# A change to a kernel

A Trainium2 kernel in raw Bass. Each change is traced through the code before it is run; then its result is given, and at the end why.

## The inputs

From the reference program:

~~~python
D_MODEL = 1024
BATCH = 1
SEQ = 256
DEPTH = 2
N_MIXERS = 2
N_RET_LAYERS = (DEPTH + 1) // 2
N_CONV_LAYERS = DEPTH // 2
RET_HEADS = D_MODEL // 256
RET_QK_DIM = D_MODEL // RET_HEADS
RET_V_DIM = 2 * D_MODEL // RET_HEADS
RET_CHUNK = 128
ROPE_BASE = 10000.0
CONV_WIDTH = 31
FF_DIM = 7 * D_MODEL // 2
N_EXPERTS = 8
TOP_K = 2
EPS = 1e-6
kernel_name = "hybrid_retention_conformer_moe"
_drawn_inputs = setup_inputs
def setup_inputs(seed: int = 0) -> dict:
    key = jax.random.key(seed)
    ks = jax.random.split(key, 20)
    f32 = jnp.float32
    D, F, E = D_MODEL, FF_DIM, N_EXPERTS
    ret_in = 2 * RET_HEADS * RET_QK_DIM + 2 * RET_HEADS * RET_V_DIM
    ret_v = RET_HEADS * RET_V_DIM
    def nrm(k, shape, fan_in):
        return jax.random.normal(k, shape, f32) * (fan_in ** -0.5)
    def gain(k, shape):
        return 1.0 + 0.02 * jax.random.normal(k, shape, f32)
    def bias(k, shape):
        return 0.02 * jax.random.normal(k, shape, f32)
    return {
        "x": jax.random.normal(ks[0], (BATCH, SEQ, D), f32),
        "positions": jnp.broadcast_to(jnp.arange(SEQ, dtype=jnp.int32)[None, :], (BATCH, SEQ)),
        "norm_mix_g": gain(ks[1], (DEPTH, D)),
        "norm_ffn_g": gain(ks[2], (DEPTH, D)),
        "final_norm_g": gain(ks[3], (D,)),
        "ret_w_in": nrm(ks[4], (N_RET_LAYERS, D, ret_in), D),
        "ret_w_out": nrm(ks[5], (N_RET_LAYERS, ret_v, D), ret_v),
        "conv_w_pw1": nrm(ks[6], (N_CONV_LAYERS, D, 2 * D), D),
        "conv_b_pw1": bias(ks[7], (N_CONV_LAYERS, 2 * D)),
        "conv_w_dw": nrm(ks[8], (N_CONV_LAYERS, CONV_WIDTH, D), CONV_WIDTH),
        "conv_b_dw": bias(ks[9], (N_CONV_LAYERS, D)),
        "conv_ln_g": gain(ks[10], (N_CONV_LAYERS, D)),
        "conv_ln_b": bias(ks[11], (N_CONV_LAYERS, D)),
        "conv_w_pw2": nrm(ks[12], (N_CONV_LAYERS, D, D), D),
        "conv_b_pw2": bias(ks[13], (N_CONV_LAYERS, D)),
        "ffn_w_gu": nrm(ks[14], (N_RET_LAYERS, D, 2 * F), D),
        "ffn_w_down": nrm(ks[15], (N_RET_LAYERS, F, D), F),
        "moe_w_router": nrm(ks[16], (N_CONV_LAYERS, D, E), D),
        "moe_w_gu": nrm(ks[17], (N_CONV_LAYERS, E, D, 2 * F), D),
        "moe_w_down": nrm(ks[18], (N_CONV_LAYERS, E, F, D), F),
    }
def setup_inputs(seed=0):
    import zlib
    import numpy as np
    out = dict(_drawn_inputs(seed))
    spreads = {}
    factors = {'final_norm_g': 9.07,
     'conv_b_pw1': 3.942,
     'conv_ln_g': 2.844,
     'conv_ln_b': 6.661,
     'conv_b_pw2': 4.827}
    for name, (base, spread) in spreads.items():
        noise = np.random.default_rng([zlib.crc32(name.encode()), seed]).standard_normal(out[name].shape)
        drawn = base * np.exp(spread * noise) if base else spread * noise
        out[name] = __import__('jax').numpy.asarray(drawn.astype(out[name].dtype))
    for name, factor in factors.items():
        out[name] = (out[name] * factor).astype(out[name].dtype)
    return out
~~~

## The kernel

This version passes the check below. Parts that the changes do not touch are left out, as marked.

~~~python
import numpy as np
import concourse.bass as bass
from concourse import mybir
from contextlib import ExitStack
SEQ, D, P = 256, 1024, 128
TILES = SEQ // P
HEADS, DQK, DV = 4, 256, 512
FF, NE = 3584, 8
TAPS = 31
EPS = 1e-6
BANK = 512
DC = D // P
RAW, SPLIT = 6, 3
BLK = 2048
STEPS = FF // BANK
STEP_BLOCKS = 6
B_OUT = 2 * (6 * D // BANK)
B_FFN = B_OUT + 2 * D // 256
B_PW1 = B_FFN + STEPS * STEP_BLOCKS
# ... lines 20 to 30 stand in the diff
S_MAIN = STEPS + SOLO * STEPS
MIXED = 8
ROUND = STEPS + 2
def trunk(nc, x, positions, norm_mix_g, norm_ffn_g, final_norm_g, ret_w_in, ret_w_out, conv_w_pw1,
          conv_b_pw1, conv_w_dw, conv_b_dw, conv_ln_g, conv_ln_b, conv_w_pw2, conv_b_pw2, ffn_w_gu,
          ffn_w_down, moe_w_router, moe_w_gu, moe_w_down, c_mats, c_freq, c_decay, c_route, out):
# ... lines 37 to 39 left out
    with ctx:
        ctx.enter_context(nc.allow_non_contiguous_dma(reason="small vectors"))
        cursor = [(nc.sbuf_base + 63) // 64 * 64]
        def at(name, shape, dt, where=None):
            size = int(np.prod(shape[1:])) * 4
            off = cursor[0] if where is None else where
            if where is None:
                cursor[0] += (size + 63) // 64 * 64
            assert off + size <= nc.sbuf_usable_end, (name, off + size)
            return nc.alloc_sbuf_tensor_at(name, shape, dt, offset=off)
# ... lines 50 to 53 left out
        z_at = cursor[0]
        z = at("z", [P, TILES, D], f32)
        xt_at = cursor[0]
        xx = at("xx", [P, DC, TILES, 2 * P], f32r)
        xh, xl, xmix = xx[:, :, :, 0:P], xx[:, :, :, P:2 * P], xx[:, :, :, HALF:HALF + P]
        gains_at = cursor[0]
        gains = at("gains", [P, 2, D], f32)
        mats = at("mats", [P, 6, P], f32)
        ident, earlier, ones, iota, fold, share = (mats[:, i, :] for i in range(6))
        small = at("small", [48, P], f32)
        smallT = at("smallT", [P, 48], f32)
# ... lines 65 to 70 stand in the diff
        mhalf = at("mhalf", [P, 8], f32)
        stage_at = cursor[0]
        o_at = stage_at
        one_row = at("one_row", [1, P], f32, o_at)
        qk = at("qk", [P, 2, TILES, D], f32, o_at)
        o = at("o", [P, HEADS, TILES, DV], f32, o_at)
        qT = at("qT", [P, 2 * HEADS, SEQ], f32, xt_at)
        kT = at("kT", [P, 2 * HEADS, SEQ], f32, xt_at + 8192)
        oTl = at("oTl", [P, 16, SEQ], f32r, xt_at)
        v_at = o_at + 16384
        v = at("v", [P, HEADS, TILES, DV], f32, v_at)
        oTh = at("oTh", [P, 16, SEQ], f32r, v_at)
# ... lines 83 to 95 left out
        hT = at("hT", [P, 4, TILES, 2 * P], f32r, stage_at)
        hTh, hTl, hTmix = hT[:, :, :, 0:P], hT[:, :, :, P:2 * P], hT[:, :, :, HALF:HALF + P]
        sgate = at("sgate", [P, TILES, BANK], f32, stage_at + 8192)
        hid = at("hid", [P, TILES, BANK], f32, stage_at + 12288)
        gate_in, up_in = sgate[:, 0, :], hid[:, 0, :]
        gateT = sgate[:, 1, 0:2 * P].rearrange("p (c n) -> p c n", c=4)
        hidT = hid[:, 1, 0:2 * P].rearrange("p (c n) -> p c n", c=4)
# ... lines 103 to 114 stand in the diff
        hT32 = at("hT32", [P, DC, SEQ], f32, conv_at + 16384)
        m_at = conv_at + 24576
        yh = at("yh", [P, 2, D], f32r, m_at)
        yl = at("yl", [P, 2, D], f32r, m_at + 8192)
        spare = [at("spare0", [P, BLK], f32, m_at), at("spare1", [P, BLK], f32, conv_at + 8192),
                 at("spare2", [P, BLK], f32, m_at + 8192), at("spare3", [P, BLK], f32, conv_at + 16384)]
        ring = raw + spare
        onehot = at("onehot", [P, TILES, 2 * P], f32r, m_at + 16384)
        onehotT = at("onehotT", [P, 2, SEQ], f32r, m_at + 18432)
        identr = at("identr", [P, P], f32r, m_at + 20480)
        wr = at("wr", [P, DC, NE], f32, m_at + 20992)
# ... lines 126 to 130 left out
        lgT = at("lgT", [NE, SEQ], f32, m_at + 21632)
# ... lines 132 to 139 left out
        z_rows = nc.dram_tensor("z_rows", (SEQ + 1, D), f32, kind="Internal").ap()
        table = nc.dram_tensor("slot_table", (2 * NE * P, 1), f32, kind="Internal").ap()
        by_slot = table.rearrange("(p n) o -> p (n o)", p=P)
        xg = at("xg", [P, 4, D], f32, conv_at)
# ... lines 144 to 165 left out
        bank = [ctx.enter_context(nc.psum_tensor(f"bank{i}", [P, BANK], f32)) for i in range(8)]
        def sem(name):
            return ctx.enter_context(nc.semaphore(name))
# ... lines 169 to 172 left out
        pe_done = sem("pe_done")
        whi_read = sem("whi_read")
        L = {n: sem(f"ld_{n}") for n in ("x0", "x1", "pos", "gain0", "gain1", "gain2", "gain3", "gain4", "mats", "ident",
# ... lines 176 to 182 left out
        z_done = sem("z_done")
# ... lines 184 to 205 left out
        hid_done = sem("hid_done")
        hT_ps = sem("hT_ps")
        hTh_done = sem("hTh_done")
        hTl_done = sem("hTl_done")
        small_ps = sem("small_ps")
# ... lines 211 to 217 stand in the diff
        pad_set = sem("pad_set")
        y_done = sem("y_done")
        mu_ps = sem("mu_ps")
        yc_done = sem("yc_done")
        sq_done = sem("sq_done")
# ... lines 223 to 290 left out
        scat_ps = sem("scat_ps")
        dve_seq = sem("dve_seq")
        act_seq = sem("act_seq")
        out_done = sem("out_done")
        QKT = [6, 7, 0, 1, 2, 3, 4, 5]
# ... lines 296 to 306 stand in the diff
        SCAT_LAST = [bank[0], bank[2], bank[4], bank[5]]
        SIDE_BANKS = [bank[1], bank[3]]
        SIDE_DOWN = [[bank[6], bank[7]], [bank[1], bank[3]]]
        SCAT_SIDE = [bank[6], bank[7], bank[1], bank[3]]
        SIDE_ROWS = [b[:, :].rearrange("p (c t n) -> p c t n", c=2, t=2) for b in SCAT_SIDE]
# ... lines 312 to 319 left out
        def landings(block, six=0):
            place = home(block, six)
            split_in_two = sum(home(b) == place for b in range(B_PW1, min(B_PW2, block + 1)))
            if isinstance(six, int) and block < B_MOE + MOE_BLOCKS:
                return sum(home(b) == place for b in range(block + 1)) + split_in_two
            count = block // RAW + 1 + split_in_two
            if block >= B_MOE:
                first = range(B_MOE, B_MOE + MOE_BLOCKS)
                count += sum(home(b) == place for b in first) - sum(b % RAW == place for b in first)
# ... lines 329 to 331 left out
        def steps_of(part):
            each = (STEPS - 1) // PARTS
            return range(part * each, (part + 1) * each)
# ... lines 335 to 351 left out
        def _(sp):
            for t in range(TILES):
                sp.dma_start(res[:, t, :], x[0, t * P:(t + 1) * P, :]).then_inc(L[f"x{t}"], 16)
# ... lines 355 to 372 left out
            for n in range(12):
                for half in range(2):
                    load(2 * n + half, cols(ret_w_in[0], half, n * BANK))
                if n == 0:
                    sp.dma_start(posi[:, :], positions[0].rearrange("(t p) -> p t", p=P)).then_inc(L["pos"], 16)
                    sp.dma_start(freq[:, :], c_freq.partition_broadcast(P)).then_inc(L["freq"], 16)
                    for i, w in enumerate((conv_b_dw, conv_ln_g, conv_ln_b)):
                        sp.dma_start(small[i * DC:(i + 1) * DC, :], w[0].rearrange("(c p) -> c p", p=P)).then_inc(L["small"], 16)
                    sp.dma_start(small[3 * DC:5 * DC, :], conv_b_pw1[0].rearrange("(c p) -> c p", p=P)).then_inc(L["small"], 16)
                    sp.dma_start(small[5 * DC:6 * DC, :], norm_ffn_g[1].rearrange("(c p) -> c p", p=P)).then_inc(L["small"], 16)
                    sp.dma_start(wdw[:, :, :], conv_w_dw[0].rearrange("k (c p) -> (k c) p", p=P)
                                 .rearrange("(a r) p -> r a p", a=2)).then_inc(L["wdw"], 16)
# ... lines 385 to 463 left out
            for t in range(TILES):
                for h in range(2):
                    sp.wait_ge(z_done, 16 + 2 * t + h + 1)
                    cols = slice(h * BANK, (h + 1) * BANK)
# ... lines 468 to 470 left out
        def _(pool):
# ... lines 472 to 479 left out
            root(0)
            for h in range(HEADS):
                pool.wait_ge(gr_var, h + 1)
                nc.gpsimd.tensor_tensor(gr[:, 1, 2 * h:2 * h + 2], gr[:, 0, 2 * h:2 * h + 2], mhalf[:, 0:2],
                                        ALU.pow).then_inc(gr_rstd, 1)
# ... lines 485 to 490 stand in the diff
            nc.gpsimd.memset(rk[:, 5, 0, :], 0.0).then_inc(moe_set, 1)
            nc.gpsimd.memset(fill[:, :], float(SEQ)).then_inc(fill_set, 1)
            nc.gpsimd.memset(tot[:, 0:1], 0.0).then_inc(yh_done, 2)
            nc.gpsimd.memset(tot[:, 1:2], 0.0).then_inc(yl_done, 2)
            nc.gpsimd.memset(tot[:, 2:3], 0.0).then_inc(scat_ps, 2)
# ... lines 496 to 499 left out
            def build_onehot(dst, place):
                for h in range(2):
                    for n in range(2 * TILES):
                        at_ = n % 2 * P + h * HALF
                        last = nc.gpsimd.tensor_scalar(dst[:, n // 2, at_:at_ + HALF], iota[:, h * HALF:(h + 1) * HALF],
# ... lines 505 to 507 left out
            def own(ins):
                seq[0] += 1
                ins.then_inc(pool_seq, 1)
                pool.wait_ge(pool_seq, seq[0])
            pool.wait_ge(fill_set, 1)
            nc.gpsimd.dma_start(by_slot, fill[:, :]).then_inc(table_set, 16)
            nc.gpsimd.dma_start(z_rows[SEQ:SEQ + 1, :].rearrange("o (a n) -> (o a) n", a=2),
# ... lines 515 to 553 left out
            for h in range(2):
                nc.gpsimd.dma_start(flat[1][h * HALF:(h + 1) * HALF, :], by_slot[0:HALF, :]).then_inc(table_read, 16)
# ... lines 556 to 584 left out
        def _(act):
            seq = [0]
            def own(ins):
                seq[0] += 1
                ins.then_inc(act_seq, 1)
                act.wait_ge(act_seq, seq[0])
            act.dma_start(mats[:, 0, :], c_mats[:, 0, :]).then_inc(L["ident"], 16)
            act.dma_start(gains[0:1, 0, :], norm_mix_g[0:1, :]).then_inc(L["gain0"], 16)
            act.dma_start(mats[:, 1:6, :], c_mats[:, 1:6, :]).then_inc(L["mats"], 16)
            def squares(k, tiles=range(TILES)):
                for t in tiles:
                    if k == 0:
                        act.wait_ge(L[f"x{t}"], 16)
# ... lines 598 to 602 left out
            def hi(base, six=0):
                base, six = absolute(base, six)
                place = home(base, six)
                act.wait_ge(landed_in[place], 16 * landings(base, six) + 16 * six)
                if base >= SPLIT:
                    act.wait_ge(whi_read, base - SPLIT + 1 + 6 * six)
                    act.wait_ge(lo_done, base - SPLIT + 1 + 6 * six)
                nc.scalar.activation(whi[base % SPLIT][:, :], ring[place][:, :], ACT.Copy).then_inc(hi_done, 1)
            def xh_evac(k, tiles=range(TILES)):
                for t in tiles:
                    for q in range(2):
                        act.wait_ge(zT_done, 4 * k + 2 * t + q + 1)
                        nc.scalar.activation(xh[:, 4 * q:4 * q + 4, t, :],
                                             bank[2 * t + q][:, :].rearrange("p (c n) -> p c n", c=4),
                                             ACT.Copy).then_inc(xh_done, 1)
# ... lines 618 to 621 left out
            act.dma_start(gains[:, 1, :], norm_ffn_g[0].partition_broadcast(P)).then_inc(L["gain1"], 16)
            act.dma_start(decay[:, :, :], c_decay).then_inc(L["decay"], 16)
            hi(1)
            def vg(n):
                act.wait_ge(pe_done, 2 * n + 2)
# ... lines 627 to 632 left out
            for n in range(1, 12):
                hi(2 * n)
                hi(2 * n + 1)
                if n == 1:
                    act.wait_ge(small_ps, 1)
                    nc.scalar.activation(smallT[:, :], bank[4][:, 256:304], ACT.Copy).then_inc(small_sb, 1)
                    nc.scalar.activation(wdwT[:, :], bank[4][:, 0:248], ACT.Copy).then_inc(small_sb, 1)
# ... lines 640 to 647 left out
            for h in range(HEADS):
                act.wait_ge(qkT_done, 2 * h + 1)
                nc.scalar.activation(qT[:, 2 * h:2 * h + 2, :], bank[QKT[2 * h]][:, :].rearrange("p (c n) -> p c n", c=2),
                                     ACT.Copy).then_inc(qTc, 1)
            def gate(h):
                for t in range(TILES):
                    act.wait_ge(o_free, 2 * h + t + 1)
                    act.wait_ge(gr_rstd, h + 1)
                    nc.scalar.activation(o[:, h, t, :], o[:, h, t, :], ACT.Copy,
                                         scale=gr[:, 1, 2 * h + t:2 * h + t + 1]).then_inc(gated, 1)
            def oTh_evac(h):
                for t in range(TILES):
                    act.wait_ge(oT_ps, 2 * h + t + 1)
                    nc.scalar.activation(oTh[:, 4 * h:4 * h + 4, t * P:(t + 1) * P],
                                         bank[6 + t][:, :].rearrange("p (c n) -> p c n", c=4), ACT.Copy).then_inc(oTh_done, 1)
# ... lines 663 to 677 left out
            act.wait_ge(z_done, 4)
            act.dma_start(gains[:, 0, :], norm_mix_g[1].partition_broadcast(P)).then_inc(L["gain2"], 16)
# ... lines 680 to 683 left out
            act.dma_start(gains[:, 1, :], norm_ffn_g[1].partition_broadcast(P)).then_inc(L["gain3"], 16)
            def silu(s, before, tiles, scaled=False):
                act.wait_ge(pe_done, before)
# ... lines 687 to 695 left out
            def hTh_evac(s, tiles):
                act.wait_ge(hT_ps, 2 * s)
                for t in range(tiles):
                    last = nc.scalar.activation(hTh[:, :, t, :],
                                                bank[2 + t][:, :].rearrange("p (c n) -> p c n", c=4), ACT.Copy)
# ... lines 701 to 710 left out
            hi(B_FFN + 2)
            hi(B_FFN + 3)
            hi(B_FFN + 4)
            silu(None, B_FFN + 2, TILES, True)
            hi(B_FFN + 5)
            hTh_evac(1, TILES)
            hi(B_FFN + 6)
            hi(B_FFN + 7)
            hi(B_FFN + 8)
            silu(1, B_FFN + 6, TILES, True)
            hi(B_FFN + 9)
            with act.Fori(0, STEPS - 2) as i:
                step(B_FFN + 10, i + 2, i)
# ... lines 724 to 775 stand in the diff
                nc.scalar.activation(sq[:, c, :], y[:, c, :], ACT.Square).then_inc(sq_done, 1)
            for t in range(TILES):
                act.wait_ge(lnr_done, 1)
                nc.scalar.activation(diag[:, t, :], ident, ACT.Copy, scale=lnv[:, 1, t:t + 1]).then_inc(lnd_done, 1)
            for c in range(DC):
                act.wait_ge(yn_done, c + 1)
                own(nc.scalar.activation(y[:, c, :], y[:, c, :], ACT.Silu, bias=smallT[:, 2 * DC + c:2 * DC + c + 1],
                                         scale=smallT[:, DC + c:DC + c + 1]))
                nc.scalar.activation(xh[:, c, :, :], y[:, c, :].rearrange("p (t n) -> p t n", t=TILES), ACT.Copy).then_inc(vh_done, 1)
            hi(B_PW2 + 3)
            hi(B_MOE)
            hi(B_MOE + 1)
            for t in range(TILES):
# ... lines 789 to 791 left out
                nc.scalar.activation(hT32[:, 0:4, t * P:(t + 1) * P],
                                     bank[2 * t][:, :].rearrange("p (c n) -> p c n", c=4), ACT.Copy).then_inc(hT32_done, 1)
            squares(3, (1,))
            for t in range(TILES):
                act.wait_ge(lgT_ps, t + 1)
                nc.scalar.activation(lgT[:, t * P:(t + 1) * P], bank[4 + t][0:NE, 0:P], ACT.Copy).then_inc(lgT_done, 1)
            for t in range(TILES):
                act.wait_ge(z_done, 12 + 2 * t + 2)
                act.wait_ge(rstd_done, 6 + t + 1)
                nc.scalar.activation(z[:, t, :], z[:, t, :], ACT.Copy, scale=rstd[:, t:t + 1]).then_inc(zn_done, 1)
            hi(B_MOE + 2)
            nc.scalar.activation(identr[:, :], ident, ACT.Copy).then_inc(identr_done, 1)
            act.wait_ge(lg_max, 1)
            nc.scalar.activation(rk[:, 0, :, :], rk[:, 7, :, :], ACT.Exp).then_inc(ex_done, 1)
            nc.scalar.activation(warm[:, 0:1], smallT[:, 0:1], ACT.Silu)
# ... lines 807 to 809 left out
            def xh_gathered(e, banks=bank):
                for q in range(2):
                    act.wait_ge(gather_ps, 2 * e + q + 1)
                    nc.scalar.activation(xh[:, 4 * q:4 * q + 4, 0, :], banks[q][:, :].rearrange("p (c n) -> p c n", c=4),
                                         ACT.Copy).then_inc(xeh_done, 1)
# ... lines 815 to 820 left out
            def ohT_evac(e, tiles):
                act.wait_ge(ohT_ps, e + 1)
                nc.scalar.activation(onehotT[:, 0:tiles, :],
                                     bank[6][:, 0:tiles * SEQ].rearrange("p (s n) -> p s n", s=tiles),
                                     ACT.Copy).then_inc(ohT_done, 1)
            def y_hi(used):
                act.wait_ge(pe_done, used)
                for n in range(2):
                    nc.scalar.activation(yh[:, 0, n * BANK:(n + 1) * BANK], DOWN[0][n][:, :], ACT.Copy).then_inc(yh_done, 1)
            def y_hi2(used):
                act.wait_ge(pe_done, used)
# ... lines 832 to 860 left out
            def gate_out(s, before):
                act.wait_ge(pe_done, before)
                act.wait_ge(hid_done, 2 * s)
                act.wait_ge(hT_ps, 2 * s)
                nc.scalar.activation(gate_in, bank[0][:, :], ACT.Copy).then_inc(silu_done, 1)
            def up_out(before):
                act.wait_ge(pe_done, before)
                nc.scalar.activation(up_in, bank[2][:, :], ACT.Copy).then_inc(hid_done, 1)
# ... lines 869 to 872 left out
            def hidT_hi(s):
                act.wait_ge(hid_done, 2 * s)
                nc.scalar.activation(hT[:, :, 0, HALF:P], hidT, ACT.Copy).then_inc(hTh_done, 1)
# ... lines 876 to 901 left out
            def side_gates_out(before):
                act.wait_ge(pe_done, before)
                nc.scalar.activation(side_hid[:, 1, :], SIDE_BANKS[1][:, :], ACT.Copy).then_inc(gate1_out, 1)
# ... lines 905 to 914 left out
            def hidden_hi(s, kind):
                if kind == FEW:
                    act.wait_ge(hid_done, hids(s))
                    nc.scalar.activation(hT[:, :, 0, HALF:P], hidT, ACT.Copy).then_inc(hTh_done, 1)
                else:
                    hTh_evac(s, 1)
            def gates(s, before, kind):
                act.wait_ge(pe_done, before)
                act.wait_ge(hid_done, hids(s))
                if kind == FEW:
                    act.wait_ge(hT_ps, 2 * s)
                    nc.scalar.activation(gate_in, bank[0][:, :], ACT.Copy).then_inc(silu_done, 1)
                else:
                    nc.scalar.activation(sgate[:, 0, :], bank[0][:, :], ACT.Silu).then_inc(silu_done, 3)
            def ups(s, before, kind):
                if kind == FEW:
                    up_out(before)
                    act.wait_ge(hT_ps, 2 * s + 1)
                    nc.scalar.activation(gate_sum, halves_of(bank[0])[0], ACT.Copy).then_inc(silu_done, 1)
# ... lines 934 to 939 left out
            def turned(s, kind):
                if kind == FEW:
# ... lines 942 to 944 left out
                    nc.scalar.activation(up_sum, halves_of(bank[2])[0], ACT.Copy).then_inc(hid_done, 1)
# ... lines 946 to 986 left out
            def side_y_hi():
                act.wait_ge(side_done, 1)
                act.wait_ge(tile1_free, 2 * MAINS)
                for n in range(2):
                    nc.scalar.activation(yh[:, 0, n * BANK:(n + 1) * BANK], SIDE_DOWN[0][n][:, :], ACT.Copy).then_inc(yh_done, 1)
                nc.scalar.activation(yh[:, 1, :], acc[:, :], ACT.Copy).then_inc(side_yh_done, 1)
# ... lines 993 to 1001 left out
            def main_onehotT_out(i):
                act.wait_ge(ohT_ps, i + SOLO + 1)
                nc.scalar.activation(onehotT[:, 0, :], bank[3][:, 0:SEQ], ACT.Copy).then_inc(ohT_done, 1)
# ... lines 1005 to 1072 left out
            nc.scalar.activation(onehotT[:, 0, :], bank[5][:, 0:SEQ], ACT.Copy).then_inc(ohT_done, 1)
            act.wait_ge(side_ohT_ps, 1)
            nc.scalar.activation(side_onehotT[:, :, :], bank[4][:, :].rearrange("p (s n) -> p s n", s=2),
                                 ACT.Copy).then_inc(side_ohT_done, 1)
            act.wait_ge(side_gather_ps, 1)
            for q in range(4):
                for t, xb in enumerate((xb0, xb1)):
                    nc.scalar.activation(xb[:, 2 * q:2 * q + 2, 0:P], SIDE_ROWS[q][:, :, t, :],
                                         ACT.Copy).then_inc(side_xh_done, 1)
# ... lines 1082 to 1104 left out
            act.wait_ge(pe_done, B_MOE + MOE_BLOCKS * NE)
            for n in range(2):
                nc.scalar.activation(last_yh[:, n * BANK:(n + 1) * BANK], DOWN[0][n][:, :], ACT.Copy).then_inc(yh_done, 1)
            squares(4)
        @block.vector
        def _(dve):
            seq = [0]
            def own(ins):
                seq[0] += 1
                ins.then_inc(dve_seq, 1)
                dve.wait_ge(dve_seq, seq[0])
            def lo(base, six=0):
                base, six = absolute(base, six)
                dve.wait_ge(hi_done, base + 1 + 6 * six)
                if base >= SPLIT:
                    dve.wait_ge(pe_done, base - SPLIT + 1 + 6 * six)
# ... lines 1121 to 1125 left out
            def normalise(k, t, halves=(0, 1)):
                dve.wait_ge(L[f"gain{k}"], 16)
                dve.wait_ge(rstd_done, 2 * k + t + 1)
                for h in halves:
                    cols = slice(h * BANK, (h + 1) * BANK)
                    nc.vector.scalar_tensor_tensor(z[:, t, cols], res[:, t, cols], rstd[:, t:t + 1],
                                                   gains[:, k % 2, cols], ALU.mult, ALU.mult).then_inc(z_done, 1)
# ... lines 1133 to 1146 left out
            def normalise_first(t):
                dve.wait_ge(gain_ps, 1)
                dve.wait_ge(rstd_done, t + 1)
                for h in range(2):
                    cols = slice(h * BANK, (h + 1) * BANK)
                    nc.vector.scalar_tensor_tensor(z[:, t, cols], res[:, t, cols], rstd[:, t:t + 1],
                                                   bank[4 + h][:, :], ALU.mult, ALU.mult).then_inc(z_done, 1)
# ... lines 1154 to 1161 left out
            dve.wait_ge(L["pos"], 16)
            dve.wait_ge(L["freq"], 16)
# ... lines 1164 to 1182 left out
            def rope(n):
                dve.wait_ge(pe_done, 2 * n + 2)
# ... lines 1185 to 1213 left out
            dve.wait_ge(L["decay"], 16)
# ... lines 1215 to 1259 left out
            def residual(n, used, banks=DOWN):
                for t in range(TILES):
                    if t == 0:
                        dve.wait_ge(half_down, n)
                    else:
                        dve.wait_ge(pe_done, used)
# ... lines 1266 to 1279 left out
            def times_gain(k, t):
                dve.wait_ge(L[f"gain{k}"], 16)
                dve.wait_ge(res_done, 2 * k - 1 + t)
                for h in range(2):
                    cols = slice(h * BANK, (h + 1) * BANK)
                    nc.vector.tensor_tensor(z[:, t, cols], res[:, t, cols], gains[:, k % 2, cols], ALU.mult).then_inc(z_done, 1)
# ... lines 1286 to 1289 left out
            dve.wait_ge(pe_done, B_FFN)
# ... lines 1291 to 1296 left out
            def hidden_scaled(s, used):
                dve.wait_ge(pe_done, used)
# ... lines 1299 to 1303 left out
            def hidden(s, used, tiles):
                dve.wait_ge(pe_done, used)
# ... lines 1306 to 1322 left out
            def vl(c):
                dve.wait_ge(vh_done, c + 1)
                nc.vector.tensor_tensor(xl[:, c, :, :], y[:, c, :].rearrange("p (t n) -> p t n", t=TILES),
                                        xh[:, c, :, :].bitcast(f32), ALU.subtract).then_inc(vl_done, 1)
            for b in range(2, 6):
# ... lines 1328 to 1336 stand in the diff
            lo(B_PW1 - 2)
            hTl_evac(STEPS, TILES)
            lo(B_PW1 - 1)
            lo(B_PW1)
            residual(2, B_PW1)
            xl_evac(2)
            for b in range(1, 4):
                lo(B_PW1 + b)
            dve.wait_ge(small_sb, 2)
            dve.wait_ge(pad_set, 1)
            def glu(q):
# ... lines 1348 to 1355 stand in the diff
            def tap(c, k):
                if k:
                    dve.wait_ge(tap_seq, done[c])
                else:
                    dve.wait_ge(u_done, c + 1)
                w = wdwT[:, k * DC + c:k * DC + c + 1]
                if k == 0:
                    ins = nc.vector.tensor_scalar(y[:, c, :], uT[:, c, 0:SEQ], w, smallT[:, c:c + 1], ALU.mult, ALU.add)
                else:
                    ins = nc.vector.scalar_tensor_tensor(y[:, c, :], uT[:, c, k:k + SEQ], w, y[:, c, :], ALU.mult, ALU.add)
                ins.then_inc(tap_seq, 1)
                count[0] += 1
                done[c] = count[0]
            glu(0)
            lo(B_PW1 + 4)
            for k in range(7):
                if k == 4:
                    lo(B_PW1 + 5)
                tap(0, k)
                tap(1, k)
            glu(1)
            lo(B_PW1 + 6)
            for k in range(5):
                if k == 3:
                    lo(B_PW1 + 7)
                tap(0, 7 + k)
                tap(2, k)
                tap(1, 7 + k)
                tap(3, k)
            glu(2)
            for k in range(8):
                tap(0, 12 + k)
                tap(1, 12 + k)
                tap(2, 5 + k)
            glu(3)
# ... lines 1391 to 1409 stand in the diff
                                    ALU.mult).then_inc(wr_done, 1)
            dve.wait_ge(mu_ps, 1)
            for c in range(DC):
                nc.vector.tensor_tensor(y[:, c, :], y[:, c, :], bank[0][:, 0:SEQ], ALU.subtract).then_inc(yc_done, 1)
            dve.wait_ge(var_ps, 1)
# ... lines 1415 to 1418 left out
            for c in range(DC):
                nc.vector.tensor_tensor(y[:, c, :], y[:, c, :], bank[3][:, 0:SEQ], ALU.mult).then_inc(yn_done, 1)
                if c >= 2:
                    vl(c - 2)
                if c in (4, 6):
                    lo(B_PW2 + c // 2 - 1)
            for c in range(DC - 2, DC):
                vl(c)
            lo(B_PW2 + 3)
            dve.wait_ge(L["bias2"], 16)
            for t in range(TILES):
                last = nc.vector.tensor_tensor(res[:, t, :], res[:, t, :], bias2[:, :], ALU.add)
# ... lines 1431 to 1435 left out
            dve.wait_ge(pe_done, B_MOE)
# ... lines 1437 to 1445 left out
            dve.wait_ge(L["route"], 16)
# ... lines 1447 to 1528 left out
            def shares():
# ... lines 1530 to 1645 left out
            def main_hidden(s, used, kind):
                if kind == FULL:
                    dve.wait_ge(pe_done, used)
# ... lines 1649 to 1655 left out
            def side_hidden(n, used):
                dve.wait_ge(pe_done, used)
# ... lines 1658 to 1873 left out
        def _(pe):
# ... lines 1875 to 1889 left out
            def columns(base, acc, half, ready=None, tiles=TILES, six=0):
# ... lines 1891 to 1899 left out
                last.then_inc(pe_done, 1)
            def rows(base, ah, al, first_chunk, start, stop, six=0, banks=DOWN):
# ... lines 1902 to 1928 left out
                low(1).then_inc(pe_done, 1)
# ... lines 1930 to 1937 left out
            def expert_gates(base, half, need, six):
                pe.wait_ge(hi_done, base + 1 + 6 * six)
                with pe.If(need < 1):
                    block_columns(base, bank[0], half, 0, HALF_FULL, six, final=True).then_inc(pe_done, 1)
                with pe.Else():
                    with pe.If(need > 1):
                        block_columns(base, bank[1], half, 1, FULL, six)
                    block_columns(base, bank[0], half, 0, FULL, six, final=True).then_inc(pe_done, 1)
            def expert_ups(base, half, need, six):
                pe.wait_ge(hi_done, base + 1 + 6 * six)
                with pe.If(need < 1):
                    block_columns(base, bank[2], half, 0, HALF_FULL, six, final=True).then_inc(pe_done, 1)
                with pe.Else():
# ... lines 1951 to 1955 left out
                    block_columns(base, bank[2], half, 0, FULL, six, final=True).then_inc(pe_done, 1)
# ... lines 1957 to 1981 left out
            def expert_rows(base, first_chunk, stop, need, six):
                pe.wait_ge(hi_done, base + 1 + 6 * six)
                with pe.If(need < 1):
                    block_rows(base, first_chunk, stop, 0, HALF_FULL, six, final=True).then_inc(pe_done, 1)
                with pe.Else():
# ... lines 1987 to 1991 left out
                    block_rows(base, first_chunk, stop, 0, FULL, six, final=True).then_inc(pe_done, 1)
            def turn(k):
                for t in range(TILES):
                    for c in range(DC):
                        if c % 4 == 0:
                            pe.wait_ge(z_done, 4 * k + 2 * t + c // 4 + 1)
# ... lines 1998 to 2002 left out
            pe.wait_ge(L["gain0"], 16)
# ... lines 2004 to 2007 left out
            pe.wait_ge(L["ident"], 16)
            turn(0)
            for n in range(3):
# ... lines 2011 to 2014 left out
                if n == 0:
                    pe.wait_ge(L["mats"], 16)
                    pe.wait_ge(L["wdw"], 16)
                    pe.wait_ge(L["small"], 80)
                    for a in range(2):
                        nc.tensor.transpose(bank[4][:, a * 124:(a + 1) * 124], wdw[:, a, :], ident[0:124, 0:124])
                    nc.tensor.transpose(bank[4][:, 256:304], small[:, :], ident[0:48, 0:48]).then_inc(small_ps, 1)
# ... lines 2022 to 2048 left out
            def values(h):
# ... lines 2050 to 2064 left out
                nc.tensor.matmul(dst[:, :], S[:, h % 2, SEQ:384], v[:, h, 1, :], start=False, stop=True).then_inc(o_ps, 1)
# ... lines 2066 to 2164 left out
            def channels(q, half):
                base = B_PW1 + 2 * q + half
                acc = [bank[pw1_bank(q) + m][:, 0:SEQ].rearrange("p (t n) -> p t n", t=TILES) for m in range(4)]
# ... lines 2168 to 2182 left out
                for m in range(4):
                    for c in range(4):
                        kc, wl = 4 * half + c, wlo[base % SPLIT][:, c * BANK + m * P:c * BANK + (m + 1) * P]
                        last = nc.tensor.matmul(acc[m], wl, xh[:, kc, :, :], start=False, stop=kc == DC - 1)
                last.then_inc(pe_done, 1)
            for q in range(4):
                if q >= 2:
                    pe.wait_ge(u_done, 2 * q - 2)
                for half in range(2):
# ... lines 2192 to 2218 stand in the diff
                    last = nc.tensor.matmul(bank[1 + t][:, 0:1], sq[:, c, t * P:(t + 1) * P], share[:, 0:1],
                                            start=c == 0, stop=c == DC - 1)
            last.then_inc(var_ps, 1)
            for t in range(TILES):
                pe.wait_ge(lnd_done, t + 1)
                last = nc.tensor.matmul(bank[3][:, t * P:(t + 1) * P], ones, diag[:, t, :], start=True, stop=True)
            last.then_inc(lnb_ps, 1)
            for r in range(4):
                base = B_PW2 + r
                pe.wait_ge(hi_done, base + 1)
                for c in range(2):
                    kc = 2 * r + c
                    for part, ready in ((xh, vh_done), (xl, vl_done)):
                        pe.wait_ge(ready, kc + 1)
                        for t in range(TILES):
                            for n in range(2):
                                last = nc.tensor.matmul(DOWN[t][n][:, :], part[:, kc, t, :],
# ... lines 2236 to 2247 left out
                last.then_inc(pe_done, 1)
# ... lines 2249 to 2308 left out
            def scatter(e, tiles, banks=SCAT, back=onehotT, halves=(0, 1)):
                for n in halves:
                    cols = slice(n * BANK, (n + 1) * BANK)
                    pe.wait_ge(yl_done, 2 * e + n + 1)
                    for t in range(TILES):
                        for s in range(tiles):
                            dst, where = banks[2 * t + n][:, :], back[:, s, t * P:(t + 1) * P]
# ... lines 2316 to 2329 left out
            def opening_gates(e, need):
                six = STEPS * e
                for half in range(2):
# ... lines 2333 to 2335 left out
                    with pe.If(need < 1):
                        block_columns(base, bank[0], half, 0, HALF_FULL, six, final=True).then_inc(pe_done, 1)
                    with pe.Else():
                        with pe.If(need > 1):
                            block_columns(base, bank[0], half, 0, FULL, six)
                        with pe.Else():
                            block_columns(base, bank[0], half, 0, FULL, six, final=True).then_inc(pe_done, 1)
            def expert(e, need):
# ... lines 2344 to 2354 left out
                with pe.If(need > 1):
                    pe.wait_ge(xel2_done, wide_before(pe, e) + 1)
                    gates_first(1, six).then_inc(pe_done, 2)
# ... lines 2358 to 2411 left out
            def main_columns(base, dst, half, need, six):
                pe.wait_ge(hi_done, base + 1 + 6 * six)
                with pe.If(need < 1):
                    block_columns(base, dst, half, 0, HALF_FULL, six, final=True).then_inc(pe_done, 1)
                with pe.Else():
                    block_columns(base, dst, half, 0, FULL, six, final=True).then_inc(pe_done, 1)
# ... lines 2418 to 2429 left out
            def main_rows(base, first_chunk, stop, need, six):
                pe.wait_ge(hi_done, base + 1 + 6 * six)
                with pe.If(need < 1):
                    block_rows(base, first_chunk, stop, 0, HALF_FULL, six, final=True).then_inc(pe_done, 1)
                with pe.Else():
                    block_rows(base, first_chunk, stop, 0, FULL, six, final=True).then_inc(pe_done, 1)
# ... lines 2436 to 2454 left out
            def side_columns(base, half, need, six):
# ... lines 2456 to 2466 left out
                columns_lo(base, SIDE_BANKS[0], half, 2, FULL).then_inc(pe_done, 1)
            def side_fold(need, n):
                pe.wait_ge(gate1_out, n)
                with pe.If(need > 2):
                    nc.tensor.matmul(SIDE_BANKS[1][:, :], ident, side_hid[:, 1, :], start=True, stop=True).then_inc(gate1_ps, 1)
                with pe.Else():
                    nc.tensor.matmul(SIDE_BANKS[1][:, :], fold, side_hid[:, 1, :], start=True, stop=True).then_inc(gate1_ps, 1)
# ... lines 2474 to 2480 left out
            def side_rows(base, r, need, six):
# ... lines 2482 to 2496 left out
                rows_lo(base, 2 * r, False, 0, FULL, SIDE_DOWN, side_hT).then_inc(pe_done, 1)
# ... lines 2498 to 2638 left out
~~~

## The check

Each version is built for the chip and then run in the instruction-level simulator with its race detector on. The run must end, and the outputs must be finite and agree with the reference within bounds. A version can fail by a data race, a semaphore race, a deadlock, NaN or inf, wrong values, a read of memory that it has not written, or a refusal by the build. The simulator fills memory that was never written with NaN and refuses most reads of bytes that still belong to an earlier tile.

## Change 1, to the kernel above

~~~diff
--- before.py
+++ after.py
@@ -20,11 +20,15 @@
 B_PW2 = B_PW1 + 8
 B_MOE = B_PW2 + 4
 PAD = TAPS - 1
+PHASE = (PAD + SEQ) // 2
 FULL, HALF_FULL = 1, 2
 FEW, WIDE = 3, 4
 MOE_BLOCKS = STEPS * STEP_BLOCKS
 HALF = P // 2
-VECTOR_CHUNKS = 5
+VECTOR_CHUNKS = 4
+GROUPS = 2 * (DC - VECTOR_CHUNKS)
+EARLY_GROUPS = 5
+SHIFTS = (TAPS + 1) // 2
 QUARTER = D // 4
 SOLO, MAINS, SIDE = 3, 4, 7
 B_MAIN = B_MOE + SOLO * MOE_BLOCKS
@@ -65,6 +69,7 @@
         wdw = at("wdw", [124, 2, P], f32)
         wdwT = at("wdwT", [P, TAPS * DC], f32)
         ss = at("ss", [P, 2], f32)
+        group_bias = at("group_bias", [P, GROUPS], f32, cursor[0] - 32)
         ms = at("ms", [P, 2], f32)
         rstd = at("rstd", [P, 2], f32)
         lnv = at("lnv", [P, 2, 2], f32)
@@ -103,12 +108,18 @@
         gate_sum = sgate[:, 1, 2 * P:4 * P].rearrange("p (c n) -> p c n", c=4)
         up_sum = hid[:, 1, 2 * P:4 * P].rearrange("p (c n) -> p c n", c=4)
         conv_at = stage_at + 16384
-        sig = at("sig", [P, 4, SEQ], f32, conv_at)
+        sig_tiles = [at("sig0", [P, 2, SEQ], f32, stage_at + 8192),
+                     at("sig1", [P, 2, SEQ], f32, conv_at + 24576 + 16384)]
         y = at("y", [P, DC, SEQ], f32, z_at)
         sq = at("sq", [P, DC, SEQ], f32, conv_at + 8192)
         unread = at("unread", [P, TILES, D], f32, conv_at + 16384)
         unread3 = at("unread3", [P, TILES, D], f32, conv_at)
-        uT = at("uT", [P, DC, PAD + SEQ], f32, conv_at + 16384)
+        uT = at("uT", [P, VECTOR_CHUNKS, PAD + SEQ], f32, stage_at + 10240)
+        phases = [at(f"phases{g}", [P, PHASE], f32, gains_at + 4 * PHASE * g if g < GROUPS - 1 else stage_at + 14816)
+                  for g in range(GROUPS)]
+        group_taps = at("group_taps", [P, GROUPS, TAPS + 1], f32, conv_at + 46208)
+        group_mats = [at(f"group_mats{g}", [P, SHIFTS * P], f32, where) for g, where in enumerate(
+            [conv_at + 32768, conv_at, conv_at + 8192, conv_at + 16384, conv_at + 24576, stage_at, xt_at, xt_at + 8192])]
         bias2 = at("bias2", [P, D], f32, conv_at + 16384 + 9152 + 8192)
         warm = lnv[:, 0, :]
         diag = at("diag", [P, 8, P], f32, stage_at + 8192)
@@ -211,7 +222,9 @@
         small_sb = sem("small_sb")
         sig_done = sem("sig_done")
         u_done = sem("u_done")
-        diag_done = sem("diag_done")
+        early_mats = sem("early_mats")
+        late_mats = sem("late_mats")
+        phases_done = sem("phases_done")
         tap_done = sem("tap_done")
         tap_seq = sem("tap_seq")
         y_pe = sem("y_pe")
@@ -296,11 +309,10 @@
         OB = [0, 2, 0, 0]
         DOWN_R = [[bank[2], bank[3]], [bank[4], bank[5]]]
         DOWN = [[bank[4], bank[5]], [bank[6], bank[7]]]
-        PE_TAPS = [(c, k) for c in range(VECTOR_CHUNKS, DC) for k in range(TAPS)]
         def pw1_bank(q):
             return 4 * ((q + 1) % 2)
-        def taps_to(chunk):
-            return sum(c <= chunk for c, k in PE_TAPS)
+        def sig(c):
+            return sig_tiles[c % 4 // 2][:, c % 2, :]
         SCAT = bank[4:8]
         SCAT_MAIN = [bank[1], bank[4], bank[3], bank[5]]
         ROWS_MAIN = [bank[0], bank[2]]
@@ -485,6 +497,9 @@
             root(1)
             root(2)
             nc.gpsimd.memset(uT[:, :, 0:PAD], 0.0).then_inc(pad_set, 1)
+            pool.wait_ge(z_done, 12)
+            for g in range(GROUPS):
+                nc.gpsimd.memset(phases[g][:, 0:PAD // 2], 0.0).then_inc(pad_set, 1)
             nc.gpsimd.memset(zeros[:, :].bitcast(f32), 0.0).then_inc(moe_set, 1)
             nc.gpsimd.memset(onehotT[:, :, :].bitcast(f32), 0.0).then_inc(moe_set, 1)
             nc.gpsimd.memset(comb[:, :, 0:1], 0.0).then_inc(moe_set, 1)
@@ -724,52 +739,73 @@
             hi(B_PW1 - 2)
             hTh_evac(STEPS, TILES)
             hi(B_PW1 - 1)
-            act.dma_start(bias2[:, :], conv_b_pw2[0].partition_broadcast(P)).then_inc(L["bias2"], 16)
             hi(B_PW1)
             squares(2)
             hi(B_PW1 + 1)
             xh_evac(2)
             act.dma_start(wr[:, :, :], moe_w_router[0].rearrange("(c p) e -> p c e", p=P)).then_inc(L["wr"], 16)
             act.dma_start(route[:, :], c_route.partition_broadcast(P)).then_inc(L["route"], 16)
-            act.wait_ge(z_done, 12)
-            act.dma_start(gains[:, 0, :], final_norm_g.partition_broadcast(P)).then_inc(L["gain4"], 16)
             def gate_sigmoid(q):
                 act.wait_ge(pe_done, B_PW1 + 2 * q + 2)
                 for m in range(2):
                     c = 2 * q + m
-                    nc.scalar.activation(sig[:, c % 4, :], bank[pw1_bank(q) + 2 + m][:, 0:SEQ], ACT.Sigmoid,
+                    nc.scalar.activation(sig(c), bank[pw1_bank(q) + 2 + m][:, 0:SEQ], ACT.Sigmoid,
                                          bias=smallT[:, 4 * DC + c:4 * DC + c + 1]).then_inc(sig_done, 1)
+            def group_mat(g, shares=(0, TAPS + 1)):
+                for j in range(*shares):
+                    last = nc.scalar.activation(group_mats[g][:, j * HALF:(j + 1) * HALF], fold[:, 0:HALF], ACT.Copy,
+                                                scale=group_taps[:, g, j:j + 1])
+                if shares[1] == TAPS + 1:
+                    last.then_inc(late_mats, 1)
+            def split_phases(c):
+                act.wait_ge(u_done, c + 1)
+                act.wait_ge(pad_set, GROUPS + 1)
+                for h in range(2):
+                    g = 2 * (c - VECTOR_CHUNKS) + h
+                    for r in range(2):
+                        last = nc.scalar.activation(phases[g][r * HALF:(r + 1) * HALF, PAD // 2:PHASE],
+                                                    y[h * HALF:(h + 1) * HALF, c, r:SEQ:2], ACT.Copy)
+                last.then_inc(phases_done, 1)
+            def tap_out(c):
+                for h in range(2):
+                    g = 2 * (c - VECTOR_CHUNKS) + h
+                    act.wait_ge(tap_done, g + 1)
+                    for part in range(2):
+                        lanes = slice(part * HALF, (part + 1) * HALF)
+                        last = nc.scalar.activation(y[h * HALF:(h + 1) * HALF, c, 1 - part:SEQ:2],
+                                                    bank[c][lanes, h * P:(h + 1) * P], ACT.Identity,
+                                                    bias=group_bias[lanes, g:g + 1])
+                last.then_inc(y_pe, 1)
             hi(B_PW1 + 2)
             hi(B_PW1 + 3)
             hi(B_PW1 + 4)
             gate_sigmoid(0)
+            act.wait_ge(early_mats, EARLY_GROUPS)
+            group_mat(5, (0, 8))
             hi(B_PW1 + 5)
+            group_mat(5, (8, 16))
             hi(B_PW1 + 6)
             gate_sigmoid(1)
+            group_mat(5, (16, 24))
             hi(B_PW1 + 7)
-            def build(m):
-                c, k = PE_TAPS[m]
-                if m >= 8:
-                    act.wait_ge(tap_done, m - 7)
-                nc.scalar.activation(diag[:, m % 8, :], ident, ACT.Copy,
-                                     scale=wdwT[:, k * DC + c:k * DC + c + 1]).then_inc(diag_done, 1)
-            def tap_out(c):
-                act.wait_ge(tap_done, taps_to(c))
-                nc.scalar.activation(y[:, c, :], bank[c][:, 0:SEQ], ACT.Identity,
-                                     bias=smallT[:, c:c + 1]).then_inc(y_pe, 1)
-            for m in range(8):
-                build(m)
+            group_mat(5, (24, TAPS + 1))
             gate_sigmoid(2)
             hi(B_PW2)
+            split_phases(4)
+            split_phases(5)
             gate_sigmoid(3)
-            for m in range(8, len(PE_TAPS)):
-                build(m)
-                c, k = PE_TAPS[m]
-                if k == 10 and c < 7:
-                    hi(B_PW2 + c - VECTOR_CHUNKS + 1)
-                if k == 8 and c > VECTOR_CHUNKS:
-                    tap_out(c - 1)
+            group_mat(6)
+            split_phases(6)
+            split_phases(7)
+            group_mat(7)
+            tap_out(4)
+            act.dma_start(bias2[:, :], conv_b_pw2[0].partition_broadcast(P)).then_inc(L["bias2"], 16)
+            hi(B_PW2 + 1)
+            tap_out(5)
+            hi(B_PW2 + 2)
+            tap_out(6)
             tap_out(7)
+            act.dma_start(gains[:, 0, :], final_norm_g.partition_broadcast(P)).then_inc(L["gain4"], 16)
             nc.scalar.activation(warm[:, 0:1], smallT[:, 0:1], ACT.Silu)
             for c in range(DC):
                 act.wait_ge(yc_done, c + 1)
@@ -1328,9 +1364,29 @@
                 lo(B_FFN + b)
                 if b == 4:
                     hidden_scaled(0, B_FFN + 4)
+            def group_tables():
+                for h in range(2):
+                    of = slice(h * HALF, (h + 1) * HALF)
+                    for r in range(2):
+                        lanes = slice(r * HALF, (r + 1) * HALF)
+                        nc.vector.tensor_copy(
+                            group_taps[lanes, h:GROUPS:2, 1 - r:TAPS + 1 - r],
+                            wdwT[of, :].rearrange("p (k c) -> p c k", c=DC)[:, VECTOR_CHUNKS:DC, :])
+                        nc.vector.tensor_copy(group_bias[lanes, h:GROUPS:2], smallT[of, VECTOR_CHUNKS:DC])
+                nc.vector.memset(group_taps[0:HALF, :, 0:1], 0.0)
+                own(nc.vector.memset(group_taps[HALF:P, :, TAPS:TAPS + 1], 0.0))
+            def early_mat(g):
+                nc.vector.tensor_tensor(group_mats[g][:, :].rearrange("p (j n) -> p j n", n=HALF),
+                                        fold[:, 0:HALF].unsqueeze(1).to_broadcast([P, TAPS + 1, HALF]),
+                                        group_taps[:, g, :].unsqueeze(2).to_broadcast([P, TAPS + 1, HALF]),
+                                        ALU.mult).then_inc(early_mats, 1)
+            dve.wait_ge(pe_done, B_FFN)
+            group_tables()
+            early_mat(0)
             hTl_evac(1, TILES)
             for b in range(6, 10):
                 lo(B_FFN + b)
+                early_mat(b - 5)
             hidden_scaled(1, B_FFN + 8)
             with dve.Fori(0, STEPS - 2) as i:
                 step(B_FFN + 10, i + 2, i)
@@ -1348,8 +1404,9 @@
                 for m in range(2):
                     c = 2 * q + m
                     dve.wait_ge(sig_done, c + 1)
-                    nc.vector.scalar_tensor_tensor(uT[:, c, PAD:PAD + SEQ], bank[pw1_bank(q) + m][:, 0:SEQ],
-                                                   smallT[:, 3 * DC + c:3 * DC + c + 1], sig[:, c % 4, :],
+                    u = uT[:, c, PAD:PAD + SEQ] if c < VECTOR_CHUNKS else y[:, c, :]
+                    nc.vector.scalar_tensor_tensor(u, bank[pw1_bank(q) + m][:, 0:SEQ],
+                                                   smallT[:, 3 * DC + c:3 * DC + c + 1], sig(c),
                                                    ALU.add, ALU.mult).then_inc(u_done, 1)
             done = [0] * VECTOR_CHUNKS
             count = [0]
@@ -1391,19 +1448,14 @@
             for k in range(11):
                 tap(0, 20 + k)
                 tap(1, 20 + k)
-                if k < 3:
-                    tap(2, 13 + k)
+                if k < 1:
+                    tap(2, 13)
                 else:
-                    tap(3, 2 + k)
-            for k in range(15):
-                tap(4, 2 * k)
-                tap(2, 16 + k)
-                tap(4, 2 * k + 1)
-                tap(3, 13 + k)
-            tap(3, 28)
-            tap(4, 30)
-            tap(3, 29)
-            tap(3, 30)
+                    tap(3, 4 + k)
+            for k in range(16):
+                tap(2, 14 + k)
+                tap(3, 15 + k)
+            tap(2, 30)
             lo(B_PW2)
             dve.wait_ge(L["wr"], 16)
             nc.vector.tensor_tensor(wr[:, :, :], wr[:, :, :], smallT[:, 5 * DC:6 * DC].unsqueeze(2).to_broadcast([P, DC, NE]),
@@ -2192,27 +2244,27 @@
                     channels(q, half)
             def mean_sum(c, first, last):
                 return nc.tensor.matmul(bank[0][:, 0:SEQ], share, y[:, c, :], start=first, stop=last)
-            pe.wait_ge(pad_set, 1)
-            for m, (c, k) in enumerate(PE_TAPS):
-                if k == 0:
-                    pe.wait_ge(u_done, c + 1)
-                if (c, k) == (7, 12):
-                    pe.wait_ge(u_done, 8)
-                    pe.wait_ge(tap_seq, 91)
-                    mean_sum(0, True, False)
-                    mean_sum(1, False, False)
-                    for n in range(2):
-                        pe.wait_ge(y_pe, n + 1)
-                        mean_sum(VECTOR_CHUNKS + n, False, False)
-                pe.wait_ge(diag_done, m + 1)
-                last = nc.tensor.matmul(bank[c][:, 0:SEQ], diag[:, m % 8, :], uT[:, c, k:k + SEQ],
-                                        start=k == 0, stop=k == TAPS - 1)
+            for g in range(GROUPS):
+                c, h = VECTOR_CHUNKS + g // 2, g % 2
+                pe.wait_ge(phases_done, g // 2 + 1)
+                if g < EARLY_GROUPS:
+                    pe.wait_ge(early_mats, g + 1)
+                else:
+                    pe.wait_ge(late_mats, g - EARLY_GROUPS + 1)
+                for m in range(SHIFTS):
+                    last = nc.tensor.matmul(bank[c][:, h * P:(h + 1) * P], group_mats[g][:, m * P:(m + 1) * P],
+                                            phases[g][:, m:m + P], start=m == 0, stop=m == SHIFTS - 1)
                 last.then_inc(tap_done, 1)
+            pe.wait_ge(u_done, 8)
+            pe.wait_ge(tap_seq, 91)
+            mean_sum(0, True, False)
+            mean_sum(1, False, False)
+            for n in range(DC - VECTOR_CHUNKS):
+                pe.wait_ge(y_pe, n + 1)
+                mean_sum(VECTOR_CHUNKS + n, False, False)
             pe.wait_ge(tap_seq, TAPS * VECTOR_CHUNKS)
-            for c in range(2, VECTOR_CHUNKS):
-                mean_sum(c, False, False)
-            pe.wait_ge(y_pe, 3)
-            mean_sum(7, False, True).then_inc(mu_ps, 1)
+            mean_sum(2, False, False)
+            mean_sum(3, False, True).then_inc(mu_ps, 1)
             for c in range(DC):
                 pe.wait_ge(sq_done, c + 1)
                 for t in range(TILES):
~~~

### Trace

1. The diff, hunk by hunk.
   - Constants: VECTOR_CHUNKS 5 to 4, GROUPS = 8, PHASE = 143, SHIFTS = 16, EARLY_GROUPS = 5.
   - `group_bias` goes at `cursor[0] - 32`.
   - Layout: `sig` becomes two tiles, `uT` moves to stage_at+10240, and `phases`, `group_taps` and eight `group_mats` are new.
   - Semaphores: `early_mats`, `late_mats` and `phases_done` replace `diag_done`.
   - `taps_to` is replaced by `sig(c)`.
   - Pool: eight more `pad_set` increments behind `z_done` 12.
   - ACT: `group_mat`, `split_phases` and a new `tap_out`; the bias2 and gain4 DMAs move later.
   - DVE: `group_tables` and `early_mat` in the FFN; glu writes y for c >= 4; the taps are reordered.
   - PE: 16 matmuls per group into quarter banks; the mean order changes.

2. Bytes of the small placements. `ss` needs 8 bytes of a 64-byte slot and `group_bias` takes bytes 32 to 63, so they are disjoint. `phases` 0 to 6 take 7*572 = 4004 bytes, inside gains slot 0 (4096). sig0 ends at stage+10240, uT (4*286*4 = 4576) ends at stage+14816, and phases7 ends at stage+15388, below conv_at (stage+16384). sig1 is conv+40960..43008. group_taps is conv+46208..47232, the bytes of `lgT`, which is written much later.

3. Is the polyphase arithmetic right? Lanes r hold padded samples 2i+r. Table lanes r=0 hold w[j-1], and r=1 hold w[j]. For part 0, j = 2m: w[2m-1]·u[2(m+i)] + w[2m]·u[2(m+i)+1], which is t = 2i+1. `1 - part:SEQ:2` starts at 1, which agrees. For part 1, j = 2m+1 gives t = 2i, start 0. Last trip m=15 reads columns 15..142 of 143. The two memsets zero column 0 of lanes 0:64 and column 31 of lanes 64:128, exactly the gaps. This supposes that `fold[:, 0:HALF]` is a doubled 64-identity; its constant is not printed, but `side_fold` uses it in that sense.

4. Does `group_tables` read wdwT and smallT before ACT wrote them? DVE has no `small_sb` wait there, but it has `dve.wait_ge(pe_done, B_FFN)`. ACT writes both at n == 1, before later `hi` increments that PE must see to reach B_FFN. The chain holds. The copies start at partitions 0 or 64 with one input each, and the last memset is waited by `own`. In `early_mat` both inputs start at partition 0, and the output [P,32,64] fits 8192 bytes.

5. Do the taps still cover everything? Chunk 2: 0..4, 5..12, 13, 14..29, 30. Chunk 3: 0..4, 5..14, 15..30. The loop that finishes chunks 0 and 1 ends at 14+20+24+33 = 91, matching `tap_seq, 91`. The total is 124 = 31*4. `pad_set` totals 1+8 = 9 = GROUPS+1, and DVE's wait for 1 is met by the uT memset, Pool's first increment on it.

6. Banks: q=2 uses banks 4..7. Group 0 writes bank 4 only after `phases_done` 1, hence `u_done` 5, when glu has read bank 4. Group 2 on bank 5 needs `u_done` 6. ACT's sigmoids read banks 6 and 7 before `split_phases` in ACT order. `tap_out(4)` reads bank 4 after `tap_done` 2, and both halves are done by then. PE then moves to bank 5.

7. Late matrices: group 5 at stage_at overlays hT. It is written after `gate_sigmoid(0)`, whose `pe_done` B_PW1+2 is past the last hT read. Groups 6 and 7 overlay xx and follow `gate_sigmoid(3)`, so `pe_done` B_PW1+8. phases in gains slot 0 wait for `z_done` 12, after `normalise(2, t)`. bias2 (conv+33728..37824) overlays only group_mats0, and its DMA follows `tap_out(4)`. The gain4 DMA follows `tap_out(7)`.

8. What lies under the early matrices between their build and their use? Group g is built during the FFN: 0 before `hTl_evac(1)`, then 1..4 for b = 6..9. They sit at conv+32768, conv+0, conv+8192, conv+16384 and conv+24576. PE reads them after `phases_done`, well into pw1. The v and oTh tiles at conv+0..16384 are dead at `pe_done` B_FFN. One resident remains: `unread = at("unread", [P, TILES, D], f32, conv_at + 16384)`, 8192 bytes, exactly group_mats3.

9. Is `unread` written in that interval? ACT runs `squares(2)` after `hi(B_PW1)`, when DVE has already built group 3. The store inside `squares` is in left-out lines 598 to 602, so its destination is not printed. The names and places speak: a [P, TILES, D] discard tile, and an `unread3` at conv_at for `squares(3, (1,))`, which runs beside hT32 at conv+16384. A separate tile is needed only where the common one collides, which points to k = 2 using `unread`. In the old kernel this was harmless: uT at that address was filled later.

10. Does anything rebuild group 3 afterwards? `group_mat` is called only for 5, 6 and 7. PE's group 3 waits `early_mats` 4, already met, and `phases_done` 2. So PE would multiply the phases of channels 64..127 of chunk 5 by squares of the residual.

11. Would the detector call it a race first? residual(2) on DVE comes after early_mat(3), and ACT's squares presumably wait on its `res_done`. ACT's write precedes `split_phases` and its `phases_done` on the same engine, which PE waits for. The accesses are ordered, and squares are finite. Unless the simulator refuses PE's read of bytes that belong to another tile, the result is a wrong convolution for 64 channels, spread by the layer-norm mean and variance into every channel and the router.

12. Remaining places: sig reuse for c=4 over c=0 is ordered by PE's `u_done` 2 at q=2. SP's spare loads and several Pool memset targets (`zeros`, `comb`, `rk`) are in left-out lines, so nothing is claimed. The diag tile at stage+8192 is written after `lnr_done`, later than all taps.

13. Weighing: arithmetic, counts, banks and late overlays close. The fault met first is group_mats3 on the discard tile of `squares(2)`, ordered. It rests on the unprinted destination, which is strongly indicated. The forecast is finite but wrong outputs.

Verdict before the run: it gives wrong values (chance of passing: 27 in 100).

### Result

The version was refused by the build.

~~~text
AssertionError: SBUF tensor phases1_107 offset=148156 not aligned to 32
  line 2688, in kernel: trunk(nc, *args)
  line 118, in trunk: phases = [at(f"phases{g}", [P, PHASE], f32, gains_at + 4 * PHASE * g if g < GROUPS - 1 else stage_at + 14816)
  line 53, in at: return nc.alloc_sbuf_tensor_at(name, shape, dt, offset=off)
~~~

## Trying a fix

The message belongs to `phases1`: its byte offset, 148156, is no multiple of 32. The change places it at `gains_at + 4 * PHASE * g`. `PHASE` is 143, so the stride is 572 bytes, and 148156 - 572 = 147584 = 32 * 4612 is an aligned base. `phases0` passes, and `phases1` is refused when the tensors are laid out, before anything runs. Step 2 of the trace checked space only. Of groups 0 to 6 every one after the first would be refused. A repair can round the stride up to 576, leaving the width at 143; moving the base cannot align every row. Seven rows then end at 6 * 576 + 572 = 4028, inside the 4096 bytes of gains slot 0. The change's other placements are aligned: 14816, 10240, 46208 and 40960 are multiples of 32, as is `cursor[0] - 32`.

~~~diff
--- before.py
+++ after.py
@@ -116,5 +116,5 @@
         unread3 = at("unread3", [P, TILES, D], f32, conv_at)
         uT = at("uT", [P, VECTOR_CHUNKS, PAD + SEQ], f32, stage_at + 10240)
-        phases = [at(f"phases{g}", [P, PHASE], f32, gains_at + 4 * PHASE * g if g < GROUPS - 1 else stage_at + 14816)
+        phases = [at(f"phases{g}", [P, PHASE], f32, gains_at + (4 * PHASE + 31) // 32 * 32 * g if g < GROUPS - 1 else stage_at + 14816)
                   for g in range(GROUPS)]
         group_taps = at("group_taps", [P, GROUPS, TAPS + 1], f32, conv_at + 46208)
~~~

Rows now start at multiples of 576, all aligned, and end below gains slot 1, so the layout should build. No count or access pattern changes. The refusal hid everything later: `group_mats3` shares its bytes with `unread`, likely written by `squares(2)` after `early_mat(3)`, and `tap_out` reads one group's columns of a bank after only that group's `tap_done`. Either may now show, so failure remains a little likelier than a pass. Chance of passing: 42 in 100.

The patched version failed with a data race.

~~~text
PsumBankConflict: PSUM bank conflict (core 0): Activation READ(bank4) and the earlier PE WRITE(bank4) both use PSUM bank 4, partitions 0-31, and nothing orders them: the earlier instruction is PE instruction #2393 and engine Activation is only synchronized with PE instructions through #2377. Two engines may not access one 2048-byte PSUM bank within the same 32-partition quadrant at the same time, reads included and whether or not their bytes overlap (here partitions 0-127 on PE and 0-63 on Activation): the bank is one single-ported RAM per partition and the hardware does not arbitrate. On trn2 the NEFF runs to completion and NRT reports TRAINIUM_NC_ERROR_TYPE_PSUM_COLLISION (NRT_EXEC_COMPLETED_WITH_ERR, code 1004), a colliding read can return corrupted data and a colliding Activation or DVE write is mostly dropped; measured for every pairing of a PE write, an Activation read or write and a DVE read or write in one block, clean across quadrants and across banks. Order the two with a semaphore wait, or put them on different banks. (neuron-cc's scheduler fences such pairs, in a pass con
~~~

### A second try, on top of the first

The first cause was right: the layout now builds, and a fault it hid shows. In `tap_out(4)` the Activation read of bank 4, partitions 0-63, waits for `tap_done` 1, group 0 alone. Group 1 writes other columns of that bank: PE #2393 lies `SHIFTS` = 16 instructions past the synchronised #2377. Trace step 6 assumed `tap_done` 2, but the wait is `g + 1`. Both halves must be awaited before the first read, so chunk c needs 2 * (c - VECTOR_CHUNKS + 1), for all four chunks. Separate banks would cost more. The message's tail is cut. Values were not compared, so steps 8 to 10 remain open: `squares(2)` likely overwrites `group_mats3` through `unread`. Groups 3 and 4 are therefore built after `pad_set` 1.

~~~diff
--- before.py
+++ after.py
@@ -770,5 +770,5 @@
                 for h in range(2):
                     g = 2 * (c - VECTOR_CHUNKS) + h
-                    act.wait_ge(tap_done, g + 1)
+                    act.wait_ge(tap_done, 2 * (c - VECTOR_CHUNKS + 1))
                     for part in range(2):
                         lanes = slice(part * HALF, (part + 1) * HALF)
@@ -1387,5 +1387,6 @@
             for b in range(6, 10):
                 lo(B_FFN + b)
-                early_mat(b - 5)
+                if b < 8:
+                    early_mat(b - 5)
             hidden_scaled(1, B_FFN + 8)
             with dve.Fori(0, STEPS - 2) as i:
@@ -1401,4 +1402,6 @@
             dve.wait_ge(small_sb, 2)
             dve.wait_ge(pad_set, 1)
+            early_mat(3)
+            early_mat(4)
             def glu(q):
                 for m in range(2):
~~~

Each bank is now read only after both its groups; PE never waits for `tap_out` between groups, so no cycle arises. `early_mats` still reaches 5 in group order, before `glu(0)`, and `pad_set` 1 was already awaited there. In the old kernel that wait came before DVE's `uT` writes. The open risk is left-out lines: SP loads into the spare places or Pool targets may meet the new tiles. A pass is somewhat likelier than not. Chance of passing: 60 in 100.

The patched version passed the check.

The run confirms that the build accepts the rounded stride and that the wait for both groups orders bank 4; on a chip the patched version was not run. The two patches together cure both faults. Building groups 3 and 4 later adds order that no run showed to be needed, and it was not tested alone. That `squares(2)` writes `unread`, and that `pad_set` 1 follows it, rest on left-out lines of `squares` and `root`. The printed `lo(B_PW1 + 1)`, which comes before the moved builds, already waits for a `hi_done` that ACT raises after `squares(2)`. `group_mats4` begins where `unread` ends, so group 4 needs to move only to keep the `early_mats` counts in group order. "Separate banks would cost more" is unsupported.

## Why change 1 failed

An SBUF tensor allocated at an explicit offset must start on the boundary that the assertion names. Before the change no printed placement used a computed stride; all were multiples of 32.

The second rule is in the Trainium skill's PSUM page: two engines must be ordered by bank and quadrant, whichever bytes they touch. Before the change `tap_out` waited for `taps_to(c)`, the last tap of the whole bank.

On a chip. The build refuses this version, so no program exists and nothing reaches a chip.

The trace in hindsight. Step 2 added up extents (7*572 = 4004 of 4096) and closed the placement without asking whether each start is a legal allocation offset. The printed `at` rounds its own cursor with `(size + 63) // 64 * 64`, and the other printed explicit offsets are multiples of 32. The stride of 572 bytes, no multiple of 32, pointed at the fault; the exact limit is stated only by the message.

Step 6 was false where it said that `tap_out(4)` reads bank 4 after `tap_done` 2: at h = 0 the code waits for `g + 1` = 1, while PE may be writing group 1 into other columns of that bank. The second run reported this pair. Step 13 carried the error on when it counted the banks as closed, and it named `group_mats3` as the fault met first, where the build's refusal came first.

Steps 8 to 11 made `squares(2)` overwrite `group_mats3` through `unread`, inferred from names and places because the destination is not printed. No run shown bears that out: the first stopped in the build, the second at the bank conflict, and the patched version builds that group later. The forecast of wrong values was therefore not established.

To carry over. When a change places SBUF tensors at explicit offsets, take each start modulo the allocator's 32 bytes as well as summing the extents; a computed stride must keep every start aligned. When two engines use one PSUM bank in the same 32-partition quadrant, check that something orders every such pair of accesses, whichever columns they touch; here the reader's first wait had to cover both groups' writes.
